# A change to a kernel

A Trainium2 kernel in raw Bass. Each change is traced through the code before it is run; then its result is given, and at the end why.

## The inputs

From the reference program:

~~~python
D_MODEL = 1024
BATCH = 1
SEQ = 512
DEPTH = 2
DEC_BATCH = 8
DEC_SEQ = 8
PAST_LEN = 2048
PAGE_SIZE = 128
HEAD_DIM = 64
N_MIXERS = 4
H_A = D_MODEL // (N_MIXERS * HEAD_DIM)
H_B = D_MODEL // (N_MIXERS * HEAD_DIM)
H_C = D_MODEL // (N_MIXERS * HEAD_DIM)
H_D = D_MODEL // (N_MIXERS * HEAD_DIM)
MIX_WIDTH = (H_A + H_B + H_C + H_D) * HEAD_DIM
DK_B = HEAD_DIM // 2
GLA_RANK = 16
GLA_TAU = 16.0
CHUNK = 64
Q_BLOCK = 128
ROPE_THETA = 500000.0
ROPE_DIMS = HEAD_DIM // 4
DILATIONS = ((128, 1), (512, 4), (2048, 16))
MAX_WINDOW = 2048
SB_BIAS_INIT = -6.0
D_FF = 2 * D_MODEL
EPS = 1e-6
PROJ_SIZES = (
    H_A * HEAD_DIM, H_A * HEAD_DIM, H_A * HEAD_DIM, H_A, H_A, H_A * HEAD_DIM,
    H_B * DK_B, H_B * DK_B, H_B * HEAD_DIM, H_B * HEAD_DIM, GLA_RANK,
    H_C * HEAD_DIM, H_C * HEAD_DIM, H_C * HEAD_DIM,
    H_D * HEAD_DIM, H_D * HEAD_DIM, H_D * HEAD_DIM,
)
N_IN = sum(PROJ_SIZES)
kernel_name = "hybrid_mlstm_gla_dilated_stickbreak_decoder_step"
~~~

The reference program's inputs, by name, type and shape:

~~~text
x_prompt: float32 [1, 512, 1024]
x_sample: float32 [8, 8, 1024]
cache_sb_k: float32 [2, 160, 128, 4, 64]
cache_sb_v: float32 [2, 160, 128, 4, 64]
page_table: int32 [8, 16]
cache_win_k: float32 [2, 8, 2048, 4, 64]
cache_win_v: float32 [2, 8, 2048, 4, 64]
state_mlstm_c: float32 [2, 8, 4, 64, 64]
state_mlstm_n: float32 [2, 8, 4, 64]
state_mlstm_m: float32 [2, 8, 4]
state_gla_s: float32 [2, 8, 4, 32, 64]
g_ffn1_pre: float32 [2, 1024]
w_ffn1_in: float32 [2, 1024, 4096]
w_ffn1_out: float32 [2, 2048, 1024]
g_ffn1_post: float32 [2, 1024]
g_mix_pre: float32 [2, 1024]
w_in: float32 [2, 1024, 3352]
b_ig: float32 [2, 4]
b_fg: float32 [2, 4]
g_head_a: float32 [2, 256]
w_gla_a2: float32 [2, 16, 128]
b_gla_a: float32 [2, 128]
g_head_b: float32 [2, 256]
b_sb: float32 [2, 4]
w_out: float32 [2, 1024, 1024]
g_mix_post: float32 [2, 1024]
g_ffn2_pre: float32 [2, 1024]
w_ffn2_in: float32 [2, 1024, 4096]
w_ffn2_out: float32 [2, 2048, 1024]
g_ffn2_post: float32 [2, 1024]
~~~

## The kernel

This version passes the check below. Parts that the changes do not touch are left out, as marked.

~~~python
from contextlib import ExitStack, contextmanager
import numpy as np
import concourse.bass as bass
from concourse import mybir
ALU = mybir.AluOpType
ACT = mybir.ActivationFunctionType
AX = mybir.AxisListType
F32 = mybir.dt.float32
I32 = mybir.dt.int32
F32R = mybir.dt.float32r
D_MODEL = 1024
SEQ = 512
DEPTH = 2
DEC_BATCH = 8
# ... lines 15 to 19 left out
HD = 64
H = 4
DK_B = HD // 2
# ... lines 23 to 31 left out
P = 128
KC = D_MODEL // P
W4 = H * HD
NS = DEC_BATCH * DEC_SEQ
NT = SEQ + NS
PT_TILES = SEQ // P
TILES = PT_TILES + 1
ROWS = [P] * PT_TILES + [NS]
HALF = NT // 2
FF = D_FF // P
SIZES = (W4, W4, W4, H, H, W4, H * DK_B, H * DK_B, W4, W4, RANK, W4, W4, W4, W4, W4, W4)
NAMES = ("aq", "ak", "av", "ai", "af", "ao", "bq", "bk", "bv", "bg", "blr", "cq", "ck", "cv", "dq", "dk", "dv")
COL = {n: sum(SIZES[:i]) for i, n in enumerate(NAMES)}
# ... lines 45 to 51 left out
def tok(t):
    return slice(t * P, t * P + ROWS[t])
PARTS = ((slice(0, P), slice(0, PT_TILES)), (slice(0, NS), slice(PT_TILES, TILES)))
def constants():
    f = np.float32
    c = {}
    c["ident"] = np.eye(P, dtype=f)
# ... lines 59 to 69 left out
    same = s[:, None] // DEC_SEQ == s[None, :] // DEC_SEQ
# ... lines 71 to 73 left out
    rs, rh, rq = p // (H * DEC_SEQ), p // DEC_SEQ % H, p % DEC_SEQ
    row = np.zeros((P, WIN_TILES * P), f)
# ... lines 76 to 113 left out
def stage(nc, name, sems):
    with ExitStack() as st:
        S = dict(**{s: st.enter_context(nc.semaphore(f"{name}_{s}")) for s in sems.split()})
        st2 = ExitStack()
        def sb(n, shape, dt=F32):
            return st.enter_context(nc.sbuf_tensor(f"{name}_{n}", shape, dt))
# ... lines 120 to 131 left out
def stepper(eng, sem):
    n = [0]
    def step(ins):
        n[0] += 1
        ins.then_inc(sem, 1)
# ... lines 137 to 152 left out
def half_of(half):
    return slice(half * HALF, (half + 1) * HALF)
# ... lines 155 to 157 left out
def split_hi(act, S, E, slot):
    act.activation(E["w_hi"][:, slot], E["w_raw"][:, slot], ACT.Copy).then_inc(S["w_hi"], 1)
# ... lines 160 to 163 left out
def load_ffn_in(sp, S, E, w_in, at, slot, n):
    w_v = w_in[bass.ds(at, 1)].rearrange("o (c p) (b f) -> p b (o c) f", p=P, b=2)
    dst = E["w_raw"][:, slot].rearrange("p (b c f) -> p b c f", b=2, c=KC)
    for b in range(2):
        sp.dma_start(dst[:, b], w_v[:, b, :, bass.ds(n * P, P)]).then_inc(raw_sem(S, slot), 16)
def load_project_first(sp, S, E, w_in, at, slot):
    w_v = w_in[bass.ds(at, 1)].rearrange("o (c p) f -> p (o c) f", p=P)
    (_, src, width), = BLOCKS[0][1]
    dst = E["w_raw"][:, slot].rearrange("p (c f) -> p c f", c=KC // 2)
    cs = slice(KC // 2 * slot, KC // 2 * (slot + 1))
    for x in range(2):
        sp.dma_start(dst[:, :, x * 256:(x + 1) * 256], w_v[:, cs, src + x * 256:src + (x + 1) * 256]).then_inc(
# ... lines 176 to 180 left out
class Count:
    def __init__(self, tiles):
        self.tiles = tiles
    def at(self, f, half):
        return self.tiles.index((f, half))
# ... lines 186 to 191 left out
def y_squares(act, E, S, F, units, q, fresh):
    f, half = units[q]
    if f == 0:
        dst = E["acc_y"][:, half_of(half)]
    else:
        dst = F["sq"][:, q % 2]
        if not fresh and q > 0 and y_adds(units, q - 1) > 0:
            act.wait_ge(S["y_added"], y_adds(units, q - 1))
    act.activation(dst, y_bank(E, units, q), ACT.Square).then_inc(S["y_squared"], 1)
    act.activation(E["Y"][:, f, half_of(half)], y_bank(E, units, q), ACT.Copy,
                   scale=E["gpost"][:, f:f + 1]).then_inc(S["y_gained"], 1)
# ... lines 203 to 226 left out
def y_inverse(dve, E, S, F, half, units_done):
    dve.wait_ge(S["rms_done"], 1)
    dve.reciprocal(E["inv_y"][:, half_of(half)], F["t"][:, 0]).then_inc(S["inv_done"], 1)
    dve.wait_ge(S["inv_done"], 1)
    dve.wait_ge(S["y_gained"], units_done)
def fin_vector(dve, E, S, F, N, tiles, low=True):
# ... lines 233 to 249 left out
def fin_scalar(act, E, S, F, N, tiles):
    for f, half in tiles:
        n, hs = N.at(f, half), half_of(half)
        act.wait_ge(S["x_new"], n + 1)
        act.activation(E["h_hi"][:, f, hs], E["X"][:, f, hs], ACT.Copy, scale=E["gpre"][:, f:f + 1]).then_inc(S["h_hi"], 1)
# ... lines 255 to 278 left out
def x_inverse(dve, E, S, F, inv, half, ev):
# ... lines 280 to 282 left out
    dve.reciprocal(inv[:, half_of(half)], F["t"][:, 1]).then_inc(S["inv_done"], 1)
# ... lines 284 to 315 left out
def out_last(units, fs):
    return max(units.index((f, half)) for f in fs for half in range(2))
def first_half_end(units):
    return max(q for q, (f, half) in enumerate(units) if half == 0)
def post_sync(sp, S, E, w, l, nk, base, qs, warm):
    width = SLOT // nk
    wv = w[bass.ds(l, 1)].rearrange("o (k p) n -> p (o k) n", p=P)
    for q in qs:
# ... lines 324 to 326 left out
        dst = E["w_raw"][:, n % 2].rearrange("p (k n) -> p k n", k=nk)
        for i in range(0, nk, nk // 2):
            sp.dma_start(dst[:, i:i + nk // 2], wv[:, i:i + nk // 2, q * width:(q + 1) * width]).then_inc(
                raw_sem(S, n % 2), 16)
def post_tensor(pe, E, S, St, a_hi, a_lo, nk, base, warm, operand):
    units = out_units(nk)
    width = SLOT // nk
    first = first_half_end(units)
    for q, (f, half) in enumerate(units):
# ... lines 336 to 339 left out
        hi, lo = (E[x][:, n % 2].rearrange("p (k n) -> p k n", k=nk) for x in ("w_hi", "w_lo"))
        cols = slice(f * P % width, f * P % width + P)
        for k in range(nk):
            operand(q, k, half)
            mm = split_products(pe, y_bank(E, units, q), hi[:, k, cols], lo[:, k, cols], a_hi[:, k, hs], a_lo[:, k, hs],
# ... lines 345 to 359 left out
    units = out_units(nk)
# ... lines 361 to 384 left out
    units = out_units(nk)
# ... lines 386 to 401 left out
    split_lo(dve, S, E, 0, base + D_MODEL * nk // SLOT + 1 - warm)
STAGE_SEMS = (WEIGHT_SEMS + " ".join(f"open_{n}" for n in FIN_SEMS.split()) + " "
              + " ".join(f"tail_{n}" for n in FIN_SEMS.split()) + " y_done post_gain_loaded pre_gain_loaded ")
def opening(S):
    return {n: S["open_" + n] for n in FIN_SEMS.split()}
def ending(S):
    return {n: S["tail_" + n] for n in FIN_SEMS.split()}
BLOCKS = (
# ... lines 410 to 422 stand in the diff
QK_SCALE = HD ** -0.5
PAIR = (0, 2, 4, 2)
def ffn(nc, E, l, name, w_in, w_out, g_post, kind, g_next, at_next, load_next):
    sems = STAGE_SEMS + "unit_done scaled silu_done a_done a_hi a_lo"
    with stage(nc, name, sems) as (S, sb, block):
        So, St = opening(S), ending(S)
        F = fin_buffers(sb)
        a_hi = sb("a_hi", [P, FF, NT], F32R)
# ... lines 431 to 453 left out
        def _(pe):
            def unit(i, j, first):
# ... lines 456 to 464 left out
                hi, lo = (E[x][:, slot].rearrange("p (b c f) -> p b c f", b=2, c=KC) for x in ("w_hi", "w_lo"))
                for b in range(2):
                    for c in range(KC):
                        if first and b == 0 and j % 2 == 0:
                            open_operand(pe, So, c, half)
                        mm = split_products(pe, E["ps"][:, PAIR[j] + b, 0:HALF], hi[:, b, c], lo[:, b, c],
# ... lines 471 to 473 left out
                mm.then_inc(S["unit_done"] if half == 0 else S["chunk_done"], 1)
# ... lines 475 to 490 left out
        def unit_wait(eng, i, j):
            eng.wait_ge(S["unit_done"] if j < 2 else S["chunk_done"], 2 * i + j % 2 + 1)
        @block.scalar
        def _(act):
            def unit(i, j):
# ... lines 496 to 498 left out
                act.activation(a_part(a_hi, i, j), gate[:, j, :], ACT.Copy).then_inc(S["a_hi"], 1)
# ... lines 500 to 523 left out
                dve.tensor_tensor(gate[:, j, :], E["ps"][:, PAIR[j], 0:HALF], inv_x[:, half_of(j // 2)],
                                  ALU.mult).then_inc(S["scaled"], 1)
                dve.wait_ge(S["silu_done"], 4 * i + j + 1)
                dve.tensor_tensor(gate[:, j, :], gate[:, j, :], E["ps"][:, PAIR[j] + 1, 0:HALF],
                                  ALU.mult).then_inc(S["a_done"], 1)
# ... lines 529 to 543 left out
                unit(i, 2)
                split_lo(dve, S, E, 0, 2 * i + 2)
                unit(i, 3)
                split_lo(dve, S, E, 1, 2 * i + 3)
            post_vector(dve, E, S, St, F, FF, FF, 1, "ffn")
        @block.gpsimd
        def _(pool):
            fin_gpsimd(pool, E, So, F, OPEN, LATE_TILES + SECOND_TILES)
# ... lines 552 to 558 stand in the diff
    with stage(nc, "pr", sems) as (S, sb, block):
# ... lines 560 to 566 stand in the diff
        for b, (kind_, parts) in enumerate(BLOCKS):
            if kind_ == "turned":
                width = sum(n for _, _, n in parts)
                tiles = [(m, half) for m in range(width // P) for half in range(2)]
                if b in (0, 2):
                    tiles = [(m, half) for half in range(2) for m in range(width // P)]
                units += [(b, kind_, m, half) for m, half in tiles]
                if b == 1:
# ... lines 575 to 577 left out
        tiles_of = {0: (AQ, AQ + 1, AK, AK + 2), 1: (BQ, BK), 2: (DQ, DQ + 1, DK, DK + 2)}
        numbers = [[n for n, u in enumerate(units) if u[0] == b] for b in range(len(BLOCKS))]
        chunks = 2 * len(BLOCKS)
        by_act = [u for u, (b, kind_, m, half) in enumerate(units) if kind_ == "rows" and (b + m) % 2 == 0]
        by_dve = [u for u in range(len(units)) if u not in by_act]
        @block.sync
        def _(sp):
            for b, (kind_, parts) in enumerate(BLOCKS):
                if b == 0:
                    continue
                if b == 4:
                    sp.wait_ge(So["x_new"], len(OPEN.tiles))
                    sp.dma_start(E["spill"], E["X"].rearrange("p c n -> p (c n)")).then_inc(S["spilled"], 16)
                for hc in range(2):
                    n = 2 * b + hc
                    if n >= 3:
                        sp.wait_ge(S["w_lo"], n - 2)
                    dst = E["w_raw"][:, hc].rearrange("p (c f) -> p c f", c=KH)
                    cs = slice(KH * hc, KH * hc + KH)
                    if b == 1:
                        (at, src, width), = parts
                        sp.dma_start(dst[:, :, at:at + width], w_v[:, cs, src:src + width]).then_inc(raw_sem(S, hc), 16)
                        for row, part, width in ((GATE_I, "ai", H), (GATE_F, "af", H), (LOWRANK, "blr", RANK)):
                            at = GATE_COL + row
                            sp.dma_start(dst[:, :, at:at + width], w_v[:, cs, COL[part]:COL[part] + width]).then_inc(
                                raw_sem(S, hc), 16)
                    else:
                        if len(parts) == 1:
                            (at, src, width), = parts
                            parts = ((at, src, width // 2), (at + width // 2, src + width // 2, width // 2))
                        for at, src, width in parts:
                            sp.dma_start(dst[:, :, at:at + width], w_v[:, cs, src:src + width]).then_inc(
                                raw_sem(S, hc), 16)
        @block.gpsimd
        def _(pool):
            fin_gpsimd(pool, E, So, F, OPEN, LATE_TILES + SECOND_TILES)
            pool.wait_ge(So["x_added"], OPEN_ADDS[1])
            for tile in (AK, DK):
                pool.memset(M["TR"][HD:P, tile:tile + H:2, :], 0.0)
                pool.memset(M["TR"][0:HD, tile + 1:tile + H:2, :], 0.0)
        def raw_count(n):
            return 16 * sum(4 if b == 1 else 2 for b in range(1, n // 2 + 1))
        @block.tensor
        def _(pe):
            def bank_room(u):
                if u >= BANKS:
                    if u - BANKS in by_act:
# ... lines 625 to 630 stand in the diff
                hs = half_of(half)
                for c in range(KH):
                    cc = KH * hc + c
                    if first:
                        open_operand(pe, So, cc, half)
                    if kind_ == "rows":
                        out = E["ps"][:ROWS[m], u % BANKS, 0:512]
                        ops = (E["h_hi"][:, cc, tok(m)], E["h_lo"][:, cc, tok(m)], hi[:, c, :], lo[:, c, :])
                    else:
                        cols = slice(m * P, (m + 1) * P)
                        if kind_ == "gates":
                            cols = slice(GATE_COL, GATE_COL + GATE_ROWS)
                        out = E["ps"][:cols.stop - cols.start, u % BANKS, 0:HALF]
                        ops = (hi[:, c, cols], lo[:, c, cols], E["h_hi"][:, cc, hs], E["h_lo"][:, cc, hs])
                    mm = split_products(pe, out, *ops, cc == 0, cc == KC - 1)
                return mm
            for b, mine in enumerate(numbers):
                groups = (mine[:4], mine[4:]) if len(mine) > BANKS else (mine,)
                for g, group in enumerate(groups):
                    for hc in range(2):
                        n = 2 * b + hc
                        if n > 0:
                            pe.wait_ge(S["w_lo"], n)
# ... lines 654 to 659 stand in the diff
                            elif hc == 1:
                                mm.then_inc(S["unit_done"], 1)
                            if b == 0 and g == 0 and hc == 0 and u == group[1]:
                                y_sum(pe, E, So, 1, 1)
                        if b == 0 and hc == 0:
                            x_sum(pe, E, So, g, OPEN_ADDS[g])
                if b == 0:
                    for t, r in enumerate(ROWS):
                        mm = pe.matmul(E["ps"][:r, Y_SUM, t:t + 1], E["acc_x"][:, tok(t)], E["mean"][:, 0:1], start=True,
                                       stop=True, skip_group_check=True)
                    mm.then_inc(S["col_sums"], 1)
        def unit_wait(eng, u):
# ... lines 672 to 674 left out
            else:
                eng.wait_ge(S["unit_done"], u + 1 - b)
        def copies(u):
            b, kind_, m, half = units[u]
            hs = half_of(half)
            bank = E["ps"][:, u % BANKS, :]
            if kind_ == "turned":
                tile = tiles_of[b][m]
                scale = {AK: QK_SCALE, AK + 2: QK_SCALE, BQ: DK_B ** -0.5, DQ: QK_SCALE, DQ + 1: QK_SCALE}.get(tile, 1.0)
                if tile >= KC:
                    return [(slice(0, HD), M["TR"][0:HD, tile, hs], bank[0:HD, 0:HALF], scale),
                            (slice(HD, P), M["TR"][HD:P, tile + 1, hs], bank[HD:P, 0:HALF], scale)]
                return [(slice(0, P), M["TR"][:, tile, hs], bank[:, 0:HALF], scale)]
            if kind_ == "gates":
                return [(slice(0, GATE_ROWS), M["gates"][:, hs], bank[:GATE_ROWS, 0:HALF], 1.0)]
# ... lines 690 to 703 stand in the diff
                act.wait_ge(raw_sem(S, n % 2), raw_count(n))
                act.wait_ge(S["chunk_done"], n - 1)
                split_hi(act, S, E, n % 2)
            open_scalar(act, E, S, So, F, kind)
            x_rms_scalar(act, E, So, F, 3)
            for b in range(len(BLOCKS)):
                if b + 1 < len(BLOCKS):
                    split(2 * b + 2)
                if b == 1:
                    act.wait_ge(S["col_sums"], 1)
# ... lines 714 to 727 stand in the diff
        @block.vector
        def _(dve):
            def evict(u):
                b, kind_, m, half = units[u]
                unit_wait(dve, u)
                if b >= 5:
# ... lines 734 to 740 stand in the diff
            open_vector(dve, E, S, So, F, kind, inv_x, False)
            dve.wait_ge(So["inv_done"], 2)
            dve.memset(M["VA"][:, :, :, HD:HD + 1], 1.0).then_inc(S["ones_set"], 1)
            for b in range(len(BLOCKS)):
                mine = [u for u in numbers[b] if u in by_dve]
                if len(numbers[b]) > BANKS:
                    for u in mine[:4]:
                        evict(u)
                    mine = mine[4:]
                if b == 0:
                    x_inverse(dve, E, So, F, inv_x, 1, False)
                    dve.wait_ge(So["inv_done"], 3)
                if b + 1 < len(BLOCKS):
                    split_lo(dve, S, E, 0, 2 * b + 2)
# ... lines 755 to 766 stand in the diff
                    split_lo(dve, S, E, 1, 2 * b + 3)
def place(nc, name, at, shape, dt=F32):
    return nc.alloc_sbuf_tensor_at(name, shape, dt, offset=at)
def carve(region, at, shape):
    n = 1
    for x in shape[1:]:
        n *= x
# ... lines 774 to 781 left out
ROOM_W = ROOM + 4 * 2 * KC * NT
TR_AT = ROOM - 4 * TR_TILES * NT
RB_AT = (TR_AT - 4 * TILES * (5 * W4 + H * (HD + 1))) // 32 * 32
# ... lines 785 to 787 left out
    at = 0
    for at, _ in enumerate(main):
# ... lines 790 to 799 left out
def rotary(nc, E, M, l, O, C, side, plan):
    with stage(nc, "ro", "consts dve_step turned_q turned_k act_out dve_out rotated") as (S, sb, block):
# ... lines 802 to 812 left out
        def vector_program(dve):
            step = stepper(dve, S["dve_step"])
            dve.wait_ge(S["consts"], 32)
            for rs, ts in PARTS:
                for t in range(ts.start, ts.stop):
                    v = M["CQK"][rs, t, :].rearrange("p (h d) -> p h d", h=2 * H)
                    shape = [rs.stop, 2 * H, ROPE_HALF]
                    x1, x2 = v[:, :, 0:ROPE_HALF], v[:, :, ROPE_HALF:2 * ROPE_HALF]
                    for k, (x, f) in enumerate(((x1, cos), (x2, sin), (x1, sin), (x2, cos))):
                        ins = dve.tensor_tensor(tmp[rs, k, t], x, f[rs, t, :].unsqueeze(1).to_broadcast(shape), ALU.mult)
                        if k == 3:
                            step(ins)
                        else:
                            ins.then_inc(S["dve_out"], 1)
            yield
            dve.wait_ge(S["dve_out"], 3 * TILES)
            for rs, ts in PARTS:
                for a, b, o, op in ((0, 1, 0, ALU.subtract), (2, 3, ROPE_HALF, ALU.add)):
                    v = M["CQK"][rs, ts, :].rearrange("p t (h d) -> p t h d", h=2 * H)[:, :, :, o:o + ROPE_HALF]
                    dve.tensor_tensor(v, tmp[rs, a, ts], tmp[rs, b, ts], op).then_inc(S["rotated"], 1)
            yield
            for n in range(2 * TILES):
                t, pair = n // 2, n % 2
                dve.wait_ge(S["turned_k"], n + 1)
                src = E["ps"][:, 2 + n % 2, 0:ROWS[t]]
                dve.tensor_copy(M["CKT"][0:HD, 2 * pair, tok(t)], src[0:HD])
                dve.tensor_copy(M["CKT"][HD:P, 2 * pair + 1, tok(t)], src[HD:P]).then_inc(S["dve_out"], 1)
# ... lines 840 to 842 left out
        def scalar_program(act):
            yield
            yield
            for n in range(2 * TILES):
                t, pair = n // 2, n % 2
                act.wait_ge(S["turned_q"], n + 1)
                act.activation(M["CQT"][:, pair, tok(t)], E["ps"][:, n % 2, 0:ROWS[t]], ACT.Copy,
                               scale=QK_SCALE).then_inc(S["act_out"], 1)
# ... lines 851 to 853 left out
        def tensor_program(pe):
# ... lines 855 to 857 left out
            for n in range(2 * TILES):
                t, pair = n // 2, n % 2
                r = ROWS[t]
                if n >= 2:
                    pe.wait_ge(S["act_out"], n - 1)
                    pe.wait_ge(S["dve_out"], 3 * TILES + n - 1)
                pe.transpose(E["ps"][:, n % 2, 0:r], M["CQK"][:r, t, pair * P:(pair + 1) * P],
                             E["ident"][:r, :r]).then_inc(S["turned_q"], 1)
                pe.transpose(E["ps"][:, 2 + n % 2, 0:r], M["CQK"][:r, t, W4 + pair * P:W4 + (pair + 1) * P],
                             E["ident"][:r, :r]).then_inc(S["turned_k"], 1)
# ... lines 868 to 886 left out
def head_vector(dve, S, B, h, gate):
    n = len(PARTS)
    for rs, ts in PARTS:
        dve.tensor_tensor(B["sq"][rs, ts], h[rs, ts], h[rs, ts], ALU.mult).then_inc(S["squared"], 1)
    dve.wait_ge(S["squared"], n)
    for rs, ts in PARTS:
# ... lines 893 to 896 left out
    for rs, ts in PARTS:
        dve.reciprocal(B["ssq"][rs, ts, :], B["ssq"][rs, ts, :]).then_inc(S["root_inv_done"], 1)
    dve.wait_ge(S["root_inv_done"], n)
    for rs, ts in PARTS:
        hv = h[rs, ts].rearrange("p t (h d) -> p t h d", h=H)
        dve.tensor_tensor(hv, hv, B["ssq"][rs, ts, :].unsqueeze(3).to_broadcast(list(hv.shape)),
                          ALU.mult).then_inc(S["head_scaled"], 1)
    dve.wait_ge(S["head_scaled"], n)
    for rs, ts in PARTS:
# ... lines 906 to 908 left out
def head_scalar(act, E, M, S, B, chunk, bank):
    act.wait_ge(S["ssq_done"], len(PARTS))
    for rs, ts in PARTS:
        act.activation(B["ssq"][rs, ts, :], B["ssq"][rs, ts, :], ACT.Sqrt, bias=E["eps"][rs, 0:1],
                       scale=1.0 / HD).then_inc(S["root_done"], 1)
    yield
    yield
    for t, r in enumerate(ROWS):
        for pair in range(2):
            n = 2 * t + pair
            act.wait_ge(S["head_turned"], n + 1)
            act.activation(M["mixT"][:, chunk + pair, tok(t)], E["ps"][:, bank + n % 2, 0:r], ACT.Copy).then_inc(S["head_out"], 1)
    yield
def head_tensor(pe, E, S, h, bank):
    yield
    yield
    pe.wait_ge(S["head_gated"], len(PARTS))
    for t, r in enumerate(ROWS):
        for pair in range(2):
# ... lines 928 to 930 left out
            pe.transpose(E["ps"][:, bank + n % 2, 0:r], h[:r, t, pair * P:(pair + 1) * P],
                         E["ident"][:r, :r]).then_inc(S["head_turned"], 1)
# ... lines 933 to 935 left out
def mlstm(nc, E, M, l, I, O, C, side, plan):
# ... lines 937 to 941 left out
    with stage(nc, "ml", sems) as (S, sb, block):
# ... lines 943 to 977 left out
        ps = E["ps"]
# ... lines 979 to 981 left out
        units = ML_UNITS
        U = len(units)
# ... lines 984 to 987 left out
        def queries(c):
            return slice(c * P, SEQ) if c < PT_TILES else slice(SEQ, NT)
        def sync_program(sp):
# ... lines 991 to 994 left out
            for dst, n in ((keep, "keep_a"), (sel, "head_rows"), (mask, "turned_mask"), (s_mask, "s_turned_mask"),
                           (pair_tok, "pair_tokens"), (pair_last, "pair_last"), (tok_req, "token_request")):
                sp.dma_start(dst[:], C[n]).then_inc(S["consts"], 16)
# ... lines 998 to 1003 left out
            cv = I["state_mlstm_c"][bass.ds(l, 1)].rearrange("o (q j) h d e -> j h (o d) q e", j=2)
            for j in range(2):
                for h in range(H):
                    sp.dma_start(c0[j * HD:(j + 1) * HD, :, h, 0:HD], cv[j, h]).then_inc(S["state"], 16)
# ... lines 1008 to 1039 left out
        def vector_program(dve):
# ... lines 1041 to 1072 left out
            for rs, ts in PARTS:
# ... lines 1074 to 1081 left out
            for h in range(H):
                o = (h % 2) * HD
                for j in range(2):
                    step(dve.tensor_tensor(qd[j * HD:(j + 1) * HD, h, :], M["TR"][o:o + HD, AQ + h // 2, SEQ:NT],
# ... lines 1086 to 1090 left out
            for rs, ts in PARTS:
                kv = M["KA"][rs, ts, :].rearrange("p t (h d) -> p t h d", h=H)
                step(dve.tensor_tensor(kv, kv, cols[rs, 1, ts, :].unsqueeze(3).to_broadcast(list(kv.shape)), ALU.mult))
            for h in range(H):
                dve.tensor_tensor(km[:, h], M["KA"][:NS, PT_TILES, h * HD:(h + 1) * HD].unsqueeze(1).to_broadcast(
# ... lines 1096 to 1098 left out
            for u, (h, c) in enumerate(units):
                dve.wait_ge(S["weights_done"], u + 1)
                dve.wait_ge(S["scores_done"], u + 1)
                r, w = ROWS[c], width(c)
# ... lines 1103 to 1120 left out
            for rs, ts in PARTS:
                dv = oc[rs, :, ts, HD].rearrange("p h t -> p t h")
                step(dve.tensor_copy(den[rs, ts], dv))
                step(dve.scalar_tensor_tensor(den2[rs, ts], den[rs, ts], -1.0, den[rs, ts], ALU.mult, ALU.max))
                step(dve.tensor_tensor(den2[rs, ts], den2[rs, ts], cols[rs, 2, ts, :], ALU.max))
                step(dve.reciprocal(den2[rs, ts], den2[rs, ts]))
# ... lines 1127 to 1135 left out
                step(dve.tensor_tensor(M["AO"][rs, ts, :], M["AO"][rs, ts, :],
                                       gain[rs].unsqueeze(1).to_broadcast([rs.stop, nt, W4]), ALU.mult))
            yield
            yield from head_vector(dve, S, HB, hA, M["AO"])
        def scalar_program(act):
# ... lines 1141 to 1145 left out
            act.activation(sp_[:], sp_[:], ACT.Exp, scale=-1.0).then_inc(S["act_to_dve"], 1)
# ... lines 1147 to 1152 left out
            act.activation(em[:], m[:], ACT.Exp, scale=-1.0).then_inc(S["exps_done"], 1)
# ... lines 1154 to 1172 left out
            for rs, ts in PARTS:
                act.activation(M["AO"][rs, ts, :], M["AO"][rs, ts, :], ACT.Sigmoid).then_inc(S["gate_done"], 1)
# ... lines 1175 to 1178 left out
            act.activation(np_[:], ps[:H, NB, 0:HD], ACT.Copy).then_inc(S["n_copied"], 1)
            act.activation(pn[:], ps[:4 * H, NB, P:2 * P], ACT.Copy).then_inc(S["n_copied"], 1)
            yield
            yield from head_scalar(act, E, M, S, HB, 0, 2)
        def copy_out(act, h):
# ... lines 1184 to 1186 left out
            act.activation(oc[:NS, h, PT_TILES, :],
                           ps[:NS, OUT[h % 2], PT_TILES * (HD + 1):TILES * (HD + 1)], ACT.Copy).then_inc(S["out_copied"], 1)
        def tensor_program(pe):
# ... lines 1190 to 1198 left out
            pe.transpose(ps[:NS, AUX, 3 * n:3 * n + H], ea[:], E["ident"][:H, :H]).then_inc(S["cols_turned"], 1)
# ... lines 1200 to 1208 left out
            pe.transpose(ps[:, AUX, 16:32], n0[:], E["ident"][:4 * H, :4 * H]).then_inc(S["n0_turned"], 1)
            yield
            def scores(u):
# ... lines 1212 to 1222 left out
                pe.matmul(ps[:r, SC, 0:w], M["TR"][:, AK + h, tok(c)],
                          M["TR"][:, AQ + h // 2, qs], start=True, stop=True).then_inc(S["scores_done"], 1)
# ... lines 1225 to 1274 left out
            pe.transpose(ps[:4 * H, NB, P:2 * P], c0[:, :, :, HD].rearrange("p q h -> p (q h)"), E["ident"][:]).then_inc(S["n_turned"], 1)
# ... lines 1276 to 1296 left out
def gla(nc, E, M, l, I, O, C, side, plan):
    NCH = SEQ // CHUNK
# ... lines 1299 to 1302 left out
    with stage(nc, "gl", sems) as (S, sb, block):
# ... lines 1304 to 1324 left out
        whole = sb("whole", [P, NCH + DEC_BATCH])
        upd = sb("upd", [P, W4])
        s_kd = sb("s_kd", [NS, DEC_BATCH, P])
        ps = E["ps"]
# ... lines 1329 to 1333 left out
        def sync_program(sp):
# ... lines 1335 to 1337 left out
            for dst, n in ((keep, "keep_b"), (mask, "gla_mask"), (s_mask, "s_gla_mask"), (head, "gla_head"),
                           (head_cols, "gla_cols"), (req_tok, "request_tokens"), (tok_req, "token_request")):
                sp.dma_start(dst[:], C[n]).then_inc(S["consts"], 16)
# ... lines 1341 to 1365 left out
        def vector_program(dve):
# ... lines 1367 to 1390 left out
            dve.tensor_copy(whole[:, NCH:], bsum[:, SEQ + DEC_SEQ - 1:NT:DEC_SEQ]).then_inc(S["sums_ready"], 1)
            yield
            for n, (dst, x, e) in enumerate(((qi, BQ, y), (qq, BQ, e1), (kk, BK, mid), (kd, BK, rest))):
                dve.wait_ge(S["exps_done"], n + 1)
                dve.tensor_tensor(dst[:], M["TR"][:, x, :], e[:], ALU.mult).then_inc(S["factors_ready"], 1)
# ... lines 1396 to 1445 left out
                step(dve.tensor_tensor(M["BVG"][rs, ts, W4:], M["BVG"][rs, ts, W4:],
                                       gain[rs].unsqueeze(1).to_broadcast([rs.stop, nt, W4]), ALU.mult))
# ... lines 1448 to 1450 left out
        def scalar_program(act):
            for rs, ts in PARTS:
                act.activation(M["BVG"][rs, ts, W4:], M["BVG"][rs, ts, W4:], ACT.Silu).then_inc(S["gate_done"], 1)
# ... lines 1454 to 1458 left out
            act.activation(sp_[:], sp_[:], ACT.Exp, scale=-1.0).then_inc(S["act_to_dve"], 1)
# ... lines 1460 to 1467 left out
            act.activation(mid[:], mid[:], ACT.Exp, scale=-1.0).then_inc(S["exps_done"], 1)
            act.activation(rest[:], rest[:], ACT.Exp).then_inc(S["exps_done"], 1)
            act.activation(whole[:], whole[:], ACT.Exp).then_inc(S["exps_done"], 1)
# ... lines 1471 to 1473 left out
            for t, r in enumerate(ROWS):
                act.wait_ge(S["out_done"], t + 1)
                act.activation(hB[:r, t, :], ps[:r, OUT, 0:W4], ACT.Copy).then_inc(S["out_copied"], 1)
# ... lines 1477 to 1480 left out
        def tensor_program(pe):
# ... lines 1482 to 1492 left out
            def inside(t):
                r = ROWS[t]
                pe.transpose(ps[:r, KEYS, 0:P], kd[:, tok(t)], E["ident"][:]).then_inc(S["keys_turned"], 1)
# ... lines 1496 to 1498 left out
                pe.matmul(out, kk[:, tok(t)], rhs, start=True, stop=True).then_inc(S["att_done"], 1)
# ... lines 1500 to 1590 left out
def prompt_attention(nc, E, M, l, I, O, C, side, plan):
# ... lines 1592 to 1594 left out
    units, events = PROMPT_UNITS, G["events"]
# ... lines 1596 to 1599 left out
    earlier = {u: G["turned_units"][x - 2] if x >= 2 else None for x, u in enumerate(G["turned_units"])}
    final_no = {(k[1], k[2]): x for x, k in enumerate(G["finals"])}
    with stage(nc, "pa", sems) as (S, sb, block):
        ps = E["ps"]
# ... lines 1604 to 1608 left out
        one = sb("one", [P, 1])
# ... lines 1610 to 1613 left out
        rows = sb("rows", [P, 2, W4])
# ... lines 1615 to 1621 left out
        def sync_program(sp):
# ... lines 1623 to 1626 left out
            for src, pn, sn in ((M["DKV"][:, :, 0:W4], "p_sb_k", "s_sb_k"), (M["DKV"][:, :, W4:], "p_sb_v", "s_sb_v"),
# ... lines 1628 to 1630 left out
                sp.dma_start(po, src[:, 0:PT_TILES, :]).then_inc(S["stored"], 16)
                sp.dma_start(so, src[:NS, PT_TILES, :]).then_inc(S["stored"], 16)
# ... lines 1633 to 1678 left out
        def vector_program(dve):
# ... lines 1680 to 1682 left out
            for t in range(G["ticks"]):
# ... lines 1684 to 1694 left out
                if t < len(units):
# ... lines 1696 to 1701 left out
                    if kind == "window":
                        dve.tensor_tensor_reduce(zt, score_bank(t), win_mask[:, SEQ - w:SEQ], op0=ALU.add, op1=ALU.min,
                                                 scale=-1.0, scalar=3e38, accum_out=mx[:, i, h:h + 1]
# ... lines 1705 to 1710 left out
                for u in G["out_at"].get(t, ()):
                    i, h, kind = units[u]
                    if h == H - 1:
                        x = final_no[i, kind]
                        if kind == "window":
                            dve.wait_ge(S["row_ready"], nth[u] + 1)
                            dve.reciprocal(inv[:, i], total[:, i]).then_inc(S["inverse"], 1)
# ... lines 1718 to 1726 left out
                        else:
                            dve.tensor_copy(rows[:, x % 2], out_bank(i, kind)).then_inc(S["rows_ready"], 1)
                yield
        def scalar_program(act):
            act.preload_act_table_set("natural_log_exp_and_others")
            for t in range(G["ticks"]):
# ... lines 1733 to 1737 left out
                for u in G["turn_at"].get(t, ()):
# ... lines 1739 to 1742 left out
                    act.activation(pT[:, slot_of[u], 0:w], ps[:, TURN[e % len(TURN)], 0:w],
                                   ACT.Copy).then_inc(S["turn_free"], 1)
                for i, kind in G["final_at"].get(t, ()):
                    e, chunk = events["final", i, kind], 4 if kind == "window" else 6
                    act.wait_ge(S["turned"], e + 1)
                    act.activation(M["mixT"][:, chunk:chunk + 2, i * P:(i + 1) * P],
                                   ps[:, TURN[e % len(TURN)], 0:2 * P].rearrange("p (k t) -> p k t", k=2),
                                   ACT.Copy).then_inc(S["turn_free"], 1)
                if t < len(units):
# ... lines 1752 to 1758 left out
                    else:
# ... lines 1760 to 1764 left out
                        act.activation(fu, fu, ACT.Exp, scale=-1.0).then_inc(S["exp_done"], 1)
# ... lines 1766 to 1786 left out
SLOTS = 4
SCORE_BANKS = (6,)
# ... lines 1789 to 1794 left out
    passes, units, chunks = [], [], []
# ... lines 1796 to 1798 left out
        tiles = WIN_TILES if window else N_PAGES
# ... lines 1800 to 1830 left out
        for i in range(len(c["tiles"])):
# ... lines 1832 to 1867 left out
def sample_attention(nc, st, E, M, l, I, C):
    ps = E["ps"]
    DQT, DKT = M["TR"][:, DQ:DQ + 2, :], M["TR"][:, DK:DK + H, :]
    G = side_plan()
    passes, units, chunks = G["passes"], G["units"], G["chunks"]
    U, NP_ = len(units), len(G["passes"])
# ... lines 1874 to 1886 left out
    S = {s: st.enter_context(nc.semaphore(f"sa_{s}")) for s in sems.split()}
    def sb(n, shape, dt=F32):
        return st.enter_context(nc.sbuf_tensor(f"sa_{n}", shape, dt))
# ... lines 1890 to 1902 left out
    rows = place(nc, "sa_rows", ROOM_W + 38400, [P, W4])
    one = sb("one", [P, 1])
# ... lines 1905 to 1913 left out
            c0 = c["tiles"][0] * P if c["tiles"] else WIN_TILES * P
# ... lines 1915 to 1918 left out
    def load_unit(sp, values, n):
# ... lines 1920 to 1923 left out
        if c["window"]:
            cache = I["cache_win_v"] if values else I["cache_win_k"]
            rows_ = cache[bass.ds(l, 1), SG * c["g"]:SG * c["g"] + SG].rearrange("o j r n d -> (o j) r (n d)")
            if t < FAR_TILES:
                src = rows_[:, t * 2 * P:(t + 1) * 2 * P, :].rearrange("j (a b) x -> j a b x", b=16)
                for j in range(SG):
                    sp.dma_start(slot[:, j], src[j, :, 0:8]).then_inc(sem, 16)
# ... lines 1931 to 1933 left out
        else:
# ... lines 1935 to 1939 left out
            for j, page in enumerate(pages):
                src = cache.rearrange("l q n h d -> (l q) n (h d)")[bass.ds(page, 1)].rearrange("o n x -> (o n) x")
                sp.dma_start(slot[:, j], src).then_inc(sem, 16)
# ... lines 1943 to 1945 left out
        at = chunks[m]["g"] * N_PAGES + t
# ... lines 1947 to 1960 left out
    def sync_tick(sp, t):
        nc.disable_value_cache = True
        if t == 0:
# ... lines 1964 to 1969 left out
            for dst, src in ((new_mask[:, 0], "s_win_new"), (head_cols[:], "head_cols"), (gather[:], "gather_rows")):
                sp.dma_start(dst, C[src]).then_inc(S["late_consts"], 16)
# ... lines 1972 to 2037 left out
        for i in range(max(1, len(c["tiles"]))):
# ... lines 2039 to 2094 left out
    def copy_keys_a(act, n):
# ... lines 2096 to 2099 left out
        act.activation(kt[:, n % 2, 0], ps[:, TURN_A[e % len(TURN_A)], :], ACT.Copy).then_inc(S["free_a"], 1)
# ... lines 2101 to 2162 left out
    def take(dve, c):
        m = c["m"]
        dve.wait_ge(S["scores_done"], chunk_scored(c))
        src, dst = ps[:, SCORE_BANKS[m % len(SCORE_BANKS)], 0:c["width"]], z_of(c)
        if c["window"]:
            dve.wait_ge(S["mask_loaded"], 16)
            t0 = c["tiles"][0] if c["tiles"] else 0
            mk = new_mask[:, 0, c["g"], :] if c["new"] else win_mask[:, t0 * P:t0 * P + c["width"]]
            ins = dve.tensor_tensor(dst, src, mk, ALU.add)
        else:
# ... lines 2173 to 2176 left out
            if c["new"]:
                ins = dve.scalar_tensor_tensor(dst, src, bcol[:, 0:1], new_mask[:, 1, c["g"], :], ALU.add, ALU.add)
            else:
                ins = dve.tensor_scalar(dst, src, bcol[:, 0:1], None, ALU.add)
# ... lines 2181 to 2232 left out
    return dict(S=S, zw=zw, ticks=G["ticks"], done=dict(sync=0, gpsimd=0, tensor=0, scalar=0, vector=0),
                keys=[landed(False, U - SLOTS + x) for x in range(SLOTS)], sync=sync_tick, gpsimd=gpsimd_tick, tensor=tensor_tick, scalar=scalar_tick, vector=vector_tick)
# ... lines 2235 to 2247 left out
def output(nc, E, M, l, I, g_next, load_next):
    with stage(nc, "ou", STAGE_SEMS + "mix_hi mix_lo x_loaded") as (S, sb, block):
        St = ending(S)
        F = fin_buffers(sb)
        hi = place(nc, "ou_mix_hi", RB_AT, [P, KC, NT], F32R)
        lo = place(nc, "ou_mix_lo", TR_AT + 4 * KC * NT, [P, KC, NT], F32R)
# ... lines 2254 to 2292 left out
def mixing(nc, E, l, I, O, C):
    with ExitStack() as ctx:
        def sb(n, shape, dt=F32):
            return ctx.enter_context(nc.sbuf_tensor(n, shape, dt))
        TR = ctx.enter_context(nc.sbuf_tensor("TR", [P, TR_TILES, NT], F32, side="right"))
        RB = ctx.enter_context(nc.sbuf_tensor("RB", [P, TILES * (5 * W4 + H * (HD + 1))], F32, side="right"))
        KV = TILES * H * (HD + 1)
        M = dict(
            TR=TR, gates=sb("gates", [GATE_ROWS, NT]), RB=RB,
            KA=carve(RB, 0, [P, TILES, W4]), AO=carve(RB, TILES * W4, [P, TILES, W4]),
            VA=carve(RB, 2 * TILES * W4, [P, TILES, H, HD + 1]),
            CV=carve(RB, 2 * TILES * W4 + KV, [P, TILES, W4]),
            DKV=carve(RB, 3 * TILES * W4 + KV, [P, TILES, 2 * W4]),
            BVG=E["rows"][:, :, 0:2 * W4], CQK=E["rows"][:, :, 2 * W4:4 * W4])
# ... lines 2307 to 2321 left out
def beginning(nc, E, I, C):
    sems = (WEIGHT_SEMS + " ".join(f"tail_{n}" for n in FIN_SEMS.split())
            + " loaded ident_loaded x0 x1 x2 x3 x4 cleared y_cleared rows_loaded widened turned act_out dve_out pre_gain_loaded")
    with stage(nc, "start", sems) as (S, sb, block):
# ... lines 2326 to 2375 left out
        def _(act):
            for t in range(TILES):
                act.wait_ge(S["turned"], 2 * t + 1)
                out, src = turned_view(t, 0)
# ... lines 2380 to 2386 left out
        def _(dve):
# ... lines 2388 to 2391 left out
            for t in range(TILES):
                dve.wait_ge(S["turned"], 2 * t + 2)
                out, src = turned_view(t, 1)
                dve.tensor_copy(out, src).then_inc(S["dve_out"], 1)
# ... lines 2396 to 2405 left out
def ending_stage(nc, E, O):
    sems = " ".join(f"open_{n}" for n in FIN_SEMS.split()) + " turned act_out dve_out stored"
    with stage(nc, "end", sems) as (S, sb, block):
# ... lines 2409 to 2427 left out
        def _(act):
            y_squares(act, E, So, F, LAST_UNIT, 15, True)
            y_rms_scalar(act, E, So, F, "ffn")
            for t in range(TILES):
                act.wait_ge(S["turned"], 2 * t + 1)
                dst, src = turned_view(t, 0)
                act.activation(dst, src, ACT.Copy).then_inc(S["act_out"], 1)
        @block.vector
        def _(dve):
# ... lines 2437 to 2441 left out
            for t in range(TILES):
                dve.wait_ge(S["turned"], 2 * t + 2)
                dst, src = turned_view(t, 1)
                dve.tensor_copy(dst, src).then_inc(S["dve_out"], 1)
# ... lines 2446 to 2456 left out
def program(nc, I, O, C):
    with ExitStack() as ctx:
        def sb(n, shape, dt=F32):
            return ctx.enter_context(nc.sbuf_tensor(n, shape, dt))
        E = dict(
            x=sb("x", [P, TILES * D_MODEL]), room=ctx.enter_context(nc.sbuf_tensor("room", [P, 2 * KC * NT + 3 * 2 * SLOT], F32, side="right")),
            A=sb("A", [P, 4 * NT]), ident=sb("ident", [P, P]), mean=sb("mean", [P, P]), eps=sb("eps", [P, 1]),
            gpre=sb("gpre", [P, KC]), gpost=sb("gpost", [P, KC]),
            pages=sb("pages", [1, DEC_BATCH * N_PAGES], I32),
            page_rows=sb("page_rows", [P, GROUPS * N_PAGES], I32),
            ps=ctx.enter_context(nc.psum_tensor("ps", [P, 8, 512], F32)))
# ... lines 2468 to 2503 left out
def kernel(**inputs):
# ... lines 2505 to 2507 left out
    arrays, I, O, C = {}, {}, {}, {}
    for name in INPUTS:
        a = np.ascontiguousarray(inputs[name])
        arrays[f"in_{name}"] = a
        I[name] = nc.dram_tensor(f"in_{name}", a.shape, mybir.dt.from_np(a.dtype), kind="ExternalInput").ap()
# ... lines 2513 to 2520 left out
~~~

## The check

Each version is built for the chip and then run in the instruction-level simulator with its race detector on. The run must end, and the outputs must be finite and agree with the reference within bounds. A version can fail by a data race, a semaphore race, a deadlock, NaN or inf, wrong values, a read of memory that it has not written, or a refusal by the build. The simulator fills memory that was never written with NaN and refuses most reads of bytes that still belong to an earlier tile. The race detector takes semaphore waits and drains, with what follows from them, as order. Queue order serves between TensorE's matmuls and transposes, except in the row-tile case below; on another engine it does not order a compute instruction's write after an earlier compute instruction's read, whatever the distance. It also counts as data races, when nothing orders them, two engines on one PSUM bank and 32-partition quadrant, reads included; two matmuls from different row tiles of one tiling mode into one bank and quadrant; and two Pool instructions in which different Q7 cores both read or both write the same 16 partitions, the cores being counted from each operand's start partition. A wait on an engine's compute instruction covers its earlier compute instructions. Most reads of SBUF or PSUM bytes last written under another tensor's name are refused, padding included.

## Change 1, to the kernel above

~~~diff
--- before.py
+++ after.py
@@ -410,13 +410,14 @@
     ("turned", ((0, COL["aq"], 2 * W4),)),
     ("turned", ((0, COL["bq"], W4),)),
     ("turned", ((0, COL["dq"], 2 * W4),)),
-    ("rows", ((0, COL["ak"], 2 * W4),)),
-    ("rows", ((0, COL["ao"], W4), (W4, COL["cv"], W4))),
+    ("rows", ((0, COL["av"], W4), (W4, COL["ao"], W4))),
+    ("rows", ((0, COL["cv"], W4), (W4, COL["dv"], W4))),
     ("rows", ((0, COL["bv"], 2 * W4),)),
     ("rows", ((0, COL["cq"], 2 * W4),)),
-    ("rows", ((0, COL["dk"], 2 * W4),)),
 )
 AQ, BQ, BK, CQ, DQ, AK, CK, DK = 0, 2, 3, 4, 6, 8, 8, 12
+BACK = {3: AK, 4: DK}
+BACK_BANKS = (6, 7)
 TR_TILES = 16
 GATE_I, GATE_F, LOWRANK = 0, 32, 64
 GATE_ROWS = LOWRANK + RANK
@@ -552,7 +553,7 @@
             fin_gpsimd(pool, E, St, F, TAIL, EARLY_TILES)
 def project(nc, E, M, l, w_in, kind):
     sems = (WEIGHT_SEMS + " ".join(f"open_{n}" for n in FIN_SEMS.split())
-            + " unit_done act_out dve_out ones_set spilled col_sums col_rms col_inv")
+            + " unit_done act_out dve_out ones_set spilled col_sums col_rms col_inv back_done back_out")
     KH = KC // 2
     GATE_COL = W4
     BANKS = 6
@@ -560,7 +561,7 @@
         So = opening(S)
         F = fin_buffers(sb)
         inv_x = sb("inv_x", [P, NT])
-        inv_col = sb("inv_col", [P, 2, TILES])
+        inv_col = sb("inv_col", [P, TILES])
         rms_col = sb("rms_col", [P, TILES])
         w_v = w_in[bass.ds(l, 1)].rearrange("o (c p) f -> p (o c) f", p=P)
         units = []
@@ -625,6 +626,20 @@
                         pe.wait_ge(S["act_out"], by_act.index(u - BANKS) + 1)
                     else:
                         pe.wait_ge(S["dve_out"], by_dve.index(u - BANKS) + 1)
+            def turn_back(b, t):
+                r, n = ROWS[t], TILES * list(BACK).index(b) + t
+                if t == 0:
+                    keys = [u for u in by_dve if units[u][0] == (0 if b == 3 else 2)]
+                    pe.wait_ge(S["dve_out"], by_dve.index(keys[-1]) + 1)
+                if n == 0:
+                    pe.wait_ge(S["col_inv"], 2)
+                if n >= 2:
+                    pe.wait_ge(S["back_out"], n - 1)
+                for h in range(H):
+                    rs = slice(h % 2 * HD, h % 2 * HD + HD)
+                    mm = pe.transpose(E["ps"][:r, BACK_BANKS[n % 2], h * HD:(h + 1) * HD], M["TR"][rs, BACK[b] + h, tok(t)],
+                                      E["ident"][rs, rs])
+                mm.then_inc(S["back_done"], 1)
             def products(u, hc, first):
                 b, kind_, m, half = units[u]
                 hi, lo = (E[x][:, hc].rearrange("p (c f) -> p c f", c=KH) for x in ("w_hi", "w_lo"))
@@ -654,6 +669,8 @@
                         for u in group:
                             if hc == 0:
                                 bank_room(u)
+                            if hc == 1 and b in BACK:
+                                turn_back(b, units[u][2])
                             mm = products(u, hc, b == 0 and u == group[0])
                             if u == mine[-1]:
                                 mm.then_inc(S["chunk_done"], 1)
@@ -690,14 +707,19 @@
             r = ROWS[m]
             lo, hi = bank[:r, 0:W4], bank[:r, W4:512]
             if b == 3:
-                return [(slice(0, r), M["KA"][:r, m, :], lo, QK_SCALE),
-                        (slice(0, r), M["VA"][:r, m, :, 0:HD], hi.rearrange("p (h d) -> p h d", h=H), 1.0)]
+                return [(slice(0, r), M["VA"][:r, m, :, 0:HD], lo.rearrange("p (h d) -> p h d", h=H), 1.0),
+                        (slice(0, r), M["AO"][:r, m, :], hi, 1.0)]
             if b == 4:
-                return [(slice(0, r), M["AO"][:r, m, :], lo, 1.0), (slice(0, r), M["CV"][:r, m, :], hi, 1.0)]
-            whole = {5: M["BVG"], 6: M["CQK"], 7: M["DKV"]}[b]
+                return [(slice(0, r), M["CV"][:r, m, :], lo, 1.0), (slice(0, r), M["DKV"][:r, m, W4:], hi, 1.0)]
+            whole = {5: M["BVG"], 6: M["CQK"]}[b]
             return [(slice(0, r), whole[:r, m, :], bank[:r, :], 1.0)]
-        def column(m, scale):
-            return inv_col[0:ROWS[m], 0 if scale == 1.0 else 1, m:m + 1]
+        def column(m):
+            return inv_col[0:ROWS[m], m:m + 1]
+        def rows_back(act, b, t):
+            r, n = ROWS[t], TILES * list(BACK).index(b) + t
+            act.wait_ge(S["back_done"], n + 1)
+            dst = M["KA"][:r, t, :] if b == 3 else M["DKV"][:r, t, 0:W4]
+            act.activation(dst, E["ps"][:r, BACK_BANKS[n % 2], 0:W4], ACT.Copy).then_inc(S["back_out"], 1)
         @block.scalar
         def _(act):
             def split(n):
@@ -714,14 +736,16 @@
                     for rs, ts in PARTS:
                         act.activation(rms_col[rs, ts], E["ps"][rs, Y_SUM, ts], ACT.Sqrt,
                                        bias=E["eps"][rs, 0:1]).then_inc(S["col_rms"], 1)
-                    act.wait_ge(S["col_inv"], 4)
+                    act.wait_ge(S["col_inv"], 2)
                 for u in numbers[b]:
+                    if b in BACK:
+                        rows_back(act, b, units[u][2])
                     if u in by_act:
                         unit_wait(act, u)
                         if b >= 5:
                             act.wait_ge(S["spilled"], 16)
-                        for _rs, out, src, scale in copies(u):
-                            ins = act.activation(out, src, ACT.Copy, scale=column(units[u][2], scale))
+                        for _rs, out, src, _scale in copies(u):
+                            ins = act.activation(out, src, ACT.Copy, scale=column(units[u][2]))
                         ins.then_inc(S["act_out"], 1)
                 if b + 1 < len(BLOCKS):
                     split(2 * b + 3)
@@ -734,7 +758,7 @@
                     dve.wait_ge(S["spilled"], 16)
                 for rs, out, src, scale in copies(u):
                     if kind_ == "rows":
-                        ins = dve.tensor_scalar(out, src, column(m, scale), None, ALU.mult)
+                        ins = dve.tensor_scalar(out, src, column(m), None, ALU.mult)
                     else:
                         ins = dve.scalar_tensor_tensor(out, src, scale, inv_x[rs, half_of(half)], ALU.mult, ALU.mult)
                 ins.then_inc(S["dve_out"], 1)
@@ -755,12 +779,8 @@
                 if b == 1:
                     dve.wait_ge(S["col_rms"], 2)
                     for rs, ts in PARTS:
-                        dve.reciprocal(inv_col[rs, 0, ts], rms_col[rs, ts]).then_inc(S["col_inv"], 1)
+                        dve.reciprocal(inv_col[rs, ts], rms_col[rs, ts]).then_inc(S["col_inv"], 1)
                     dve.wait_ge(S["col_inv"], 2)
-                    for rs, ts in PARTS:
-                        dve.tensor_scalar(inv_col[rs, 1, ts], inv_col[rs, 0, ts], QK_SCALE, None, ALU.mult).then_inc(
-                            S["col_inv"], 1)
-                    dve.wait_ge(S["col_inv"], 4)
                 for u in mine:
                     evict(u)
                 if b + 1 < len(BLOCKS):
~~~

### Trace

1. The diff, hunk by hunk.
   - BLOCKS goes from 8 to 7. Block 3 becomes av|ao, block 4 becomes cv|dv, 5 is bv|bg, 6 is cq|ck. BACK = {3: AK, 4: DK} and BACK_BANKS = (6, 7) are new.
   - Semaphores back_done and back_out are added.
   - inv_col shrinks from [P, 2, TILES] to [P, TILES].
   - turn_back(b, t) is new on TensorE: four transposes from M["TR"] into bank 6 or 7, waiting on dve_out, col_inv and back_out.
   - turn_back is called before products when hc == 1 and b is 3 or 4.
   - copies() redirects to VA, AO, CV and DKV[W4:]. column() loses its scale. rows_back on ScalarE copies banks 6/7 into KA or DKV[0:W4].
   - The ScalarE wait on col_inv goes from 4 to 2, and rows_back is called per unit.
   - The VectorE eviction uses column(m). The scaled reciprocal and its wait for 4 are removed.

2. Block columns. AQ|AK come turned from block 0, and DQ|DK from block 2. av and ao are each W4 = 256 wide, and so are cv and dv; two parts fill 512 columns. The load loop issues two DMAs for a block whose parts have length 2, and raw_count charges 4 for block 1 and 2 for every later block. The sum still matches for b = 3 and 4. Blocks 5 and 6 have one part, which is halved into two. Counts agree.

3. Do KA and DKV get the right values? For tile >= KC, copies() writes `M["TR"][0:HD, tile, hs]` and `M["TR"][HD:P, tile + 1, hs]`. With tiles AK = 8 and AK + 2 = 10, head 0 is in 8 low, head 1 in 9 high, head 2 in 10 low, head 3 in 11 high. turn_back reads `rs = slice(h % 2 * HD, ...)` of tile BACK[b] + h: the same halves. The Pool memsets touch the opposite halves, which are not read here. AK carries QK_SCALE and inv_x, where KA before had QK_SCALE with inv_col; DK carries 1.0, as DKV did. rows_back copies without a scale, so values are not scaled twice.

4. Are the TR bytes complete before the transposes? At t == 0 the code waits `pe.wait_ge(S["dve_out"], by_dve.index(keys[-1]) + 1)` with keys from block 0 or 2. Turned units are never in by_act, so VectorE evicts all of them and the last unit of the block is covered. Later t follow on the same queue.

5. Waits on col_inv. VectorE now adds 2 in total (two PARTS). ScalarE waits 2, VectorE waits 2, TensorE waits 2 at n == 0. Nothing printed in project still waits for 4. The col_sums in bank Y_SUM are read by the ScalarE Sqrt into rms_col; col_rms reaching 2 precedes the reciprocals, hence col_inv 2. So the first write to banks 6/7 follows that read if Y_SUM is one of them. The value of Y_SUM is in left-out lines, but the order holds either way.

6. Deadlock trial, b = 3. Numbers[3] has 5 units, so one group. ScalarE first does split(8), waiting chunk_done 7, which arrives at the end of b = 3, hc = 0, before any turn_back. TensorE at hc = 1: turn_back(3,0), n = 0, bank 6; products; turn_back(3,1), n = 1, bank 7; turn_back(3,2), n = 2, waits back_out 1. ScalarE does rows_back 0 on back_done 1, then rows_back 1, then evicts m = 1, which needs unit m = 1, issued before turn 2. Turn 3 needs back_out 2, already given. Turn 4 needs 3, given after rows_back 2. For b = 4, n = 5 waits 4 and n = 9 waits 8. ScalarE's split(10) waits chunk_done 9, set after hc = 0 of block 4. No cycle is seen.

7. Bank reuse between ScalarE and TensorE. Transposes n write bank n % 2; the last reader is rows_back n - 2, which gives back_out n - 1. The wait is exactly n - 1. ScalarE reads bank n while TensorE writes the other one, or banks 0 to 5 for products. The product banks use u % 6, so 6 and 7 are disjoint from them. This closes.

8. Now the four transposes within one turn_back. For n = 0, r = 128:
   - h = 0: input `M["TR"][0:64, 8, 0:128]`, identity [0:64, 0:64], output ps[0:128, 6, 0:64].
   - h = 1: input `M["TR"][64:128, 9, 0:128]`, identity [64:128, 64:128], output ps[0:128, 6, 64:128].
   - h = 2 starts at partition 0, and h = 3 at 64.
   Contraction is 64 rows. Per the Trainium skill on TensorE, the row of the tile position comes from where the SBUF operands start, so even h sits in row tile 0 and odd h in row tile 64, one tiling mode (64 rows, 128 columns). All four outputs land in bank 6, quadrants 0 to 3. Is anything between h = 0 and h = 1? The loop is only `mm = pe.transpose(...)`, with one `mm.then_inc(S["back_done"], 1)` after it. No semaphore wait separates them.

9. Does queue order or disjoint columns rescue this? The Trainium skill on PSUM says that different row tiles must not access one bank at the same time, that software has to synchronize them, and that the collision is by bank and quadrant, so columns 0:64 against 64:128 do not help. The check likewise exempts queue order across row tiles. The collision is therefore unordered on h = 0/1, 1/2 and 2/3 of every turn. The scores matmul in mlstm, `M["TR"][:, AK + h, tok(c)]`, uses all 128 partitions with zeroed halves and has no such pair; the new transposes take half slices.

10. Operand legality. Input and identity start at the same partition, 0 or 64, both allowed. Dtype is F32 throughout, and the output is 256 bytes wide per head inside one 2 KiB bank. The last tile has r = 64, giving output quadrants 0 and 1, with the same pairing of row tiles. Nothing here points to a refusal.

11. Remaining destinations. KA is written for rows :r, all 256 columns, by ScalarE; DKV[0:W4] by ScalarE and DKV[W4:] by either engine, at disjoint bytes. VA's ones column at HD is separate from 0:HD. DKV and CV are carved from RB, not from E["rows"], so block 4 needs no wait for the spill; BVG and CQK stay at b >= 5 with that wait.

12. Weighing. Values, counts and bank turnover trace cleanly. The one fault found is in every turn_back: transposes from row tiles 0 and 64 into one bank and the same quadrants, with no wait. It is met on every schedule at the first turn of block 3, before any output exists. The forecast is a data race reported on PSUM bank 6 between TensorE instructions.

Verdict before the run: it fails with a data race (chance of passing: 7 in 100).

### Result

The version failed with a data race.

~~~text
PsumBankConflict: PSUM bank conflict (core 0): PE WRITE(ps) and the earlier PE WRITE(ps) both use PSUM bank 6, partitions 0-31, and nothing orders them: the earlier instruction is PE instruction #2945 and engine PE is only synchronized with PE instructions through #2884. PSUM collision: two Tensor Engine matmuls from different row tiles (stationary operands at SBUF partitions 0 and 64, tiling mode 64x128) write the same PSUM bank quadrant (partitions 0-127 and 0-127) without ordering. The PE array runs different row tiles of one tiling mode concurrently; on trn2 this is NRT error 1004 (PSUM_COLLISION) at 4 or more fp32 columns per matmul and silently wrong sums at 1-2 columns.
Prior Instruction I-3139 :  PE Matmult wait:S[pr_col_inv]>=2 out=[dt.float32@ps_set+3072:[[4096, 128], [1, 64]]] in=[dt.float32@ident_set:[[128, 64], [1, 64]], dt.float32@TR_set+4608:[[9216, 64], [1, 128]]] start_tensor_calc=True stop_tensor_calc=True is_transpose=True tile_size=(64, 128) tile_position=(0, 0) 
Current Instruction I-3140 :  PE Matmult out=[dt.float32@ps_set+3136:[[4096, 128], [1, 64]]] in=[dt.float32@ident_set+8256:[[128, 64], [1, 64]], dt.float32@TR_set+595008:[[9216, 64], [1, 128]]] start_tensor_calc=True stop_tensor_calc=True is_transpose=True tile_size=(64, 128) tile_position=(64, 0) 
~~~

## Trying a fix

Steps 8 and 9 of the trace found it. The message's I-3139 and I-3140 are heads 0 and 1 of the first `turn_back` call: stationary operands at partitions 0 and 64, mode 64x128, both in bank 6, the second without a wait. Pairs 1/2 and 2/3 repeat it in every call.

~~~diff
--- before.py
+++ after.py
@@ -554,5 +554,5 @@
 def project(nc, E, M, l, w_in, kind):
     sems = (WEIGHT_SEMS + " ".join(f"open_{n}" for n in FIN_SEMS.split())
-            + " unit_done act_out dve_out ones_set spilled col_sums col_rms col_inv back_done back_out")
+            + " unit_done act_out dve_out ones_set spilled col_sums col_rms col_inv back_even back_done back_out")
     KH = KC // 2
     GATE_COL = W4
@@ -636,9 +636,12 @@
                 if n >= 2:
                     pe.wait_ge(S["back_out"], n - 1)
-                for h in range(H):
-                    rs = slice(h % 2 * HD, h % 2 * HD + HD)
-                    mm = pe.transpose(E["ps"][:r, BACK_BANKS[n % 2], h * HD:(h + 1) * HD], M["TR"][rs, BACK[b] + h, tok(t)],
-                                      E["ident"][rs, rs])
-                mm.then_inc(S["back_done"], 1)
+                for odd in range(2):
+                    if odd:
+                        pe.wait_ge(S["back_even"], n + 1)
+                    rs = slice(odd * HD, odd * HD + HD)
+                    for h in range(odd, H, 2):
+                        mm = pe.transpose(E["ps"][:r, BACK_BANKS[n % 2], h * HD:(h + 1) * HD], M["TR"][rs, BACK[b] + h, tok(t)],
+                                          E["ident"][rs, rs])
+                    mm.then_inc(S["back_done" if odd else "back_even"], 1)
             def products(u, hc, first):
                 b, kind_, m, half = units[u]
~~~

Heads 0 and 2 share row tile 0, heads 1 and 3 row tile 64, and the one crossing now waits for `back_even` at n + 1. Reuse of a bank is ordered through `back_done` and `back_out`. The wait depends only on transposes already issued, so no cycle arises, and the columns read are unchanged. One semaphore is added. A second fault behind this one, such as a later reader of the moved keys, is the main risk. Chance of passing: 83 in 100.

The patched version passed the check.

The run confirms that one wait between the even and the odd heads orders the two row tiles; the patched version was not run on a chip. The patch cures the fault and keeps the alternating banks and the turned keys. It gives up the overlap of the two row tiles inside a turn. Full-height products against identity columns could replace the half slices, but would need a wait for the Pool memsets; no run tested that.

## Why change 1 failed

The deciding rule is in the stated check and on the Trainium skill's PSUM page: different row tiles may not write one bank and quadrant at once. Queue order and disjoint columns do not help. Before the change `KA` and the key half of `DKV` came from `products`, whose operands span all 128 partitions, so these rows had no second row tile. On a chip. The PSUM page measures error 1004 at 4 or more fp32 columns, and here there are 64. This kernel was not run on one.

The trace in hindsight. Steps 8 and 9 decided it, and they hold. The spot recounts hold: `chunk_done` 7 and 9, and `back_out` waits of n - 1 (4 at n = 5, 8 at n = 9). Step 5 left `Y_SUM` open because its value is not printed, but its order did not depend on it. Step 11 rests on memory placement whose helper lines are partly left out. The patched version keeps the blocks, the unscaled copies, the `col_inv` wait of 2 and the two-bank turnover of step 7, so steps 2 to 7 met no objection in the simulator.

To carry over. When a change adds TensorE transposes or matmuls on slices of fewer than 128 partitions, list each one's SBUF start partition and tiling mode beside its PSUM bank and quadrants, and require, within one tiling mode, one row tile per bank and quadrant or a wait or an explicit drain between different ones; column separation is not enough.
